# A change to a kernel

A Trainium2 kernel in raw Bass. Each change is traced through the code before it is run; then its result is given, and at the end why.

## The inputs

From the reference program:

~~~python
D_MODEL = 1024
BATCH = 1
SEQ = 256
DEPTH = 1
HEAD_DIM = 64
DILATED_GROUPS = ((128, 1), (512, 4), (2048, 16))
N_DIL = len(DILATED_GROUPS)
HEADS_PER_GROUP = 8
N_ATTN_HEADS = N_DIL * HEADS_PER_GROUP
ATTN_WIDTH = N_ATTN_HEADS * HEAD_DIM
ATTN_OUT_WIDTH = HEADS_PER_GROUP * HEAD_DIM
ATTN_BLOCK = 128
N_REL_BUCKETS = 32
REL_MAX_DISTANCE = 2048
D_INNER = 2 * D_MODEL
SSM_HEAD_DIM = 64
N_SSM_HEADS = D_INNER // SSM_HEAD_DIM
N_SSM_GROUPS = 4
HEADS_PER_SSM_GROUP = N_SSM_HEADS // N_SSM_GROUPS
D_STATE = 128
CONV_WIDTH = 4
SSD_CHUNK = 128
XBC_WIDTH = D_INNER + 2 * N_SSM_GROUPS * D_STATE
N_BRANCHES = 2
D_FF = -(-8 * D_MODEL // (3 * 256)) * 256
IN_PROJ_WIDTH = 3 * ATTN_WIDTH + D_INNER + XBC_WIDTH + N_SSM_HEADS + N_BRANCHES * D_MODEL
EPS = 1e-6
DEPTH_2 = 4
GRID_W = 64
CTX_LEN = 256
N_MIXERS = 3
D_FF_2 = 4 * D_MODEL
GLA_HEADS = 4
GLA_KEY_DIM = D_MODEL // 2
GLA_VAL_DIM = D_MODEL
GLA_DK = GLA_KEY_DIM // GLA_HEADS
GLA_DV = GLA_VAL_DIM // GLA_HEADS
def setup_inputs(seed=0):
    out = dict(first_inputs(seed))
    for name, value in second_inputs(seed + 1).items():
        if name != "x":
            out[name + "_2"] = value
    return out
def setup_inputs(seed=0):
    import zlib
    import numpy as np
    out = dict(_drawn_inputs(seed))
    spreads = {}
    factors = {'norm1_w': 2.782,
     'conv_b': 3.427,
     'ssm_norm_w': 4.72,
     'norm2_w': 3.795,
     'g_norm_mix_2': 5.091,
     'g_norm_mlp_2': 3.401,
     'gla_b_g_2': 4.261,
     'gla_g_head_2': 8.0,
     'conv_b_pw1_2': 43.289,
     'conv_b_dw_2': 37.326,
     'conv_ln_g_2': 43.538,
     'conv_ln_b_2': 178.795,
     'conv_b_pw2_2': 64.0,
     'attn_g_q_2': 28.379,
     'attn_g_k_2': 25.991,
     'd_skip': 2.9}
    for name, (base, spread) in spreads.items():
        noise = np.random.default_rng([zlib.crc32(name.encode()), seed]).standard_normal(out[name].shape)
        drawn = base * np.exp(spread * noise) if base else spread * noise
        out[name] = __import__('jax').numpy.asarray(drawn.astype(out[name].dtype))
    for name, factor in factors.items():
        out[name] = (out[name] * factor).astype(out[name].dtype)
    return out
~~~

## The kernel

This version passes the check below. Parts that the changes do not touch are left out, as marked.

~~~python
from contextlib import ExitStack
import numpy as np
import concourse.bass as bass
from concourse import mybir
F32 = mybir.dt.float32
F32R = mybir.dt.float32r
ALU = mybir.AluOpType
ACT = mybir.ActivationFunctionType
AX = mybir.AxisListType
P = 128
D = 1024
KC = D // P
S = 256
T2 = 2 * S
EPS = 1e-6
UC = 256
# ... lines 17 to 27 left out
HD = 64
# ... lines 29 to 45 left out
GH = 4
# ... lines 47 to 59 left out
VEC, NVEC = layout([
# ... lines 61 to 115 left out
class Role:
    def __init__(self, eng, sems):
        self.eng, self.sems, self.n = eng, sems, {}
    def value(self, key):
        return self.n.get(key, 0)
    def next(self, name, k=1, key=None):
        key = key or "w " + name
        self.n[key] = self.n.get(key, 0) + k
        return self.sems[name], self.value(key)
    def made(self, name, k=1):
        self.n["m " + name] = self.n.get("m " + name, 0) + k
        return self.sems[name], k
    def answered(self, made, taken):
        return self.sems[taken], self.value("m " + made)
# ... lines 130 to 136 stand in the diff
    "gate_ready", "rel_rows", "cin_ready", "conv_ready", "xbc_ready",
    "scores_ready", "piece_ready", "fill_taken", "z_sig", "z_gated", "logits_taken", "neg_max", "exp_ready", "recip_ready", "probs_ready", "turned_ready",
    "turned_taken", "values_ready",
    "y_gated", "gates_used", "dt_abs", "dt_log", "dta_ready", "sums_ready", "xs_turned", "xs_taken", "b_turned", "b_taken",
    "toend_in", "toend_exp", "toend_ready", "state_ready", "state_taken", "cb_ready", "cb_taken",
    "spread_ready", "gap_ready", "decay_ready", "spread_exp", "mix_ready", "y_ready", "y_taken",
    "zg_ready", "z_ready", "zlog_ready", "cum_ready", "expb_ready", "gaps_ready", "kd_exp", "kd_ready",
# ... lines 144 to 181 left out
    for n, block in enumerate(u):
# ... lines 183 to 228 left out
def places(ring):
    split = [p for p, (what, k) in enumerate(ring) if not is_mod(what)]
# ... lines 231 to 239 left out
def place(nc, ctx):
    b = Buffers()
    def sb(stack, name, shape, dt=F32):
        return stack.enter_context(nc.sbuf_tensor(name, shape, dt))
    b.vec = sb(ctx, "vec", [P, NVEC])
# ... lines 245 to 249 left out
    b.part = [sb(ctx, f"part{i}", [P, T2]) for i in range(4)]
    b.rstd = sb(ctx, "rstd", [P, T2])
# ... lines 252 to 254 left out
    b.modg = [sb(ctx, f"modg{i}", [P, 2 * KC * 2]) for i in range(2)]
    b.sg = [sb(ctx, f"sg{i}", [P, T2]) for i in range(2)]
    b.small = sb(ctx, "small", [P, 64])
# ... lines 258 to 264 left out
            b.bias = [sb(st, "bias", [P, 2 * NG, S])[:], b.x[:, 0:2 * NG, S:T2]]
# ... lines 266 to 319 left out
    b.bank = [ctx.enter_context(nc.psum_tensor(f"bank{i}", [P, 512], F32)) for i in range(8)]
# ... lines 321 to 374 left out
def loads(nc, b, dram, R, sp):
# ... lines 376 to 379 left out
    sp.dma_start(b.vec[:, 0:KC], dram["vec"][:, 0:KC]).then_inc(R.sems["first_loaded"], 16)
    wall, ring = dram["wall"], dram["ring"]
    split, plain, at = places(ring)
# ... lines 383 to 392 left out
        for block in loaded_behind(*ring[pos]):
            n = vector.index(block)
            if block[1] == 0:
                sp.wait_ge(R.sems["chunk_taken"], 2 * at[("mlp_in", block[0][1] - 1), 0] + 2)
# ... lines 397 to 401 left out
            sp.dma_start(b.vec[:, KC:NVEC], dram["vec"][:, KC:NVEC]).then_inc(R.sems["params_loaded"], 16)
# ... lines 403 to 413 left out
def products(nc, b, R, pe, ring):
    mm = nc.tensor.matmul
    g = {"chunks": 0, "unit": 0, "norms": 0, "mods": 0}
    split, plain, at = places(ring)
    bank = b.bank
    cst = lambda name: b.cst[:, CST[name][0]:CST[name][0] + CST[name][1]]
    ident, ones, tri = cst("ident"), cst("ones"), cst("tri")
    def three(out, w, x, first, last):
        (wh, wl), (xh, xl) = w, x
        mm(out, wh, xh, start=first, stop=False)
        mm(out, wh, xl, start=False, stop=False)
        return mm(out, wl, xh, start=False, stop=last)
# ... lines 426 to 452 left out
    def first_units(x, tokens, kc=KC, tail=4, single=False):
        columns = [(n, c) for n in range(2) for c in range(1 if single and not n else 2)]
        made = lambda n: 2 if single and not n else 1
# ... lines 456 to 467 left out
        for m, (n, c) in enumerate(columns):
            for k in range(kc - tail, kc):
                if m == 0:
                    pe.wait_ge(*R.next("part_lo"))
# ... lines 472 to 481 left out
            pe.wait_ge(R.sems["chunk_taken"], g["chunks"] - 1)
# ... lines 483 to 530 left out
    def group_turn():
# ... lines 532 to 534 left out
        for q in range(VW // P):
            last = mm(out[:, :, q, :], b.heads[:, q * P:(q + 1) * P], cst("heads"), start=True, stop=True)
        last.then_inc(*R.made("group_ready"))
    def stage(n, x, t, fresh=False, beside=None, between=None, ahead=0, **kw):
        for k in range(n):
            what, number = ring[split[g["unit"] - max(ahead - k, 0)]]
            if k >= ahead:
                unit(x, t, fresh=fresh and k == 0, between=between and (lambda: between(k)), **kw)
            if beside:
                beside(k)
            mod = mod_beside(what, number)
            if mod:
                mods(mod[0], 1, bank[5], mod_first(*mod))
                if mod_last(*mod):
                    mod_sums(plain_blocks(mod[0]) + mod[1], mod[0], bank[5])
            layer, m = mlp_unit(what, number)
            m -= VFIRST
            if layer < LAYERS - 1 and m >= VSTEP and m % VSTEP == 0:
# ... lines 553 to 565 stand in the diff
    def norm_sum(t, n=KC, within=None):
        if g["norms"]:
            pe.wait_ge(*R.next("stat_read"))
        g["norms"] += 1
        pe.wait_ge(*R.next("square_summed", n - 2))
        mm(bank[4][:, 0:t], ones, b.part[2][:, 0:t], start=True, stop=False)
        if within:
            within()
        pe.wait_ge(*R.next("square_ready", n))
        mm(bank[4][:, 0:t], ones, b.part[(n - 1) % 2][:, 0:t], start=False, stop=True).then_inc(*R.made("sum_ready"))
    pe.wait_ge(R.sems["first_loaded"], 32)
    for c in range(KC):
        pe.wait_ge(*R.next("square_ready"))
        mm(bank[4][:, 0:S], ones, b.part[c % 4][:, 0:S], start=(c == 0), stop=(c == KC - 1)) \
            .then_inc(*R.made("first_summed" if c < KC - 1 else "sum_ready"))
    g["norms"] += 1
    stage(6, b.xn1, S, fresh=True)
    pe.wait_ge(R.sems["params_loaded"], 48)
    pe.wait_ge(R.sems["tables_loaded"], 32)
    pe.wait_ge(R.sems["stat_read"], 1)
    for gr in range(NG):
        last = mm(bank[(4, 6, 7)[gr]][0:GROUP_HEADS, 0:384], b.relb[:, gr * GROUP_HEADS:(gr + 1) * GROUP_HEADS],
                  b.rel[:, 0:384], start=True, stop=True)
    last.then_inc(*R.made("rel_rows"))
    stage(6, b.xn1, S)
    stage(6, b.xn1, S, tokens_out=True)
    pe.wait_ge(R.sems["chunk_taken"], 2 * at["z"])
# ... lines 593 to 613 left out
    def scores(n):
# ... lines 615 to 618 left out
        for odd, gr, o, col in PIECES:
            c, base = gr * 4 + j, HD * odd
            if (odd, gr) == (1, 2):
                pe.wait_ge(*R.own("piece_ready"))
# ... lines 623 to 661 left out
    parts = beside(0)
# ... lines 663 to 680 left out
    stage(4, b.ao, S, kc=4, fresh=True)
    stage(12, b.xn1, S)
    stage(1, b.xn1, S, tokens_out=True)
    pe.wait_ge(R.sems["chunk_taken"], 2 * at["gates"])
# ... lines 685 to 718 left out
    def group_sum(gr):
        pe.wait_ge(*R.next("square_ready", 2))
        pe.wait_ge(*R.next("stat_read"))
# ... lines 722 to 725 left out
        last.then_inc(*R.made("sum_ready"))
    parts = beside(16)
# ... lines 728 to 733 left out
        last = mm(bank[6][:, ct * 64 + 32:ct * 64 + 64], ones, b.dt[:, 2, ct, :], start=True, stop=True)
    last.then_inc(*R.made("sums_ready"))
    for gr in range(SSM_G):
        last = nc.tensor.transpose(bank[7][:, gr * P:(gr + 1) * P], b.bc[:, gr, 0:P], ident)
# ... lines 738 to 753 left out
    go_on(parts, 2)
    assert PREAMBLE_PARTS == 6 + 6 + 2 * SSM_G + 2
    for n in range(16):
# ... lines 757 to 762 left out
        go_on(parts, parts_by(n) - parts_by(n - 1))
    assert next(parts, None) is None
# ... lines 765 to 767 left out
    stage(1, b.big, S, fresh=True)
    group_sum(3)
    stage(3, b.big, S)
    stage(4, b.big, S, k0=KC, fresh=True)
    stage(4, b.big, S, fresh=True)
    norm_sum(S)
    keep_on(3, bank[7])
# ... lines 775 to 781 stand in the diff
        def gate_input(h, d):
            if d or h:
                pe.wait_ge(*R.answered("zg_ready", "z_ready"))
                pe.wait_ge(*R.answered("att_ready", "att_taken"))
            mm(gate_bank[:, :], b.wg2[32 * d:32 * d + 16, h * P:(h + 1) * P], b.g1[32 * d:32 * d + 16, :],
               start=True, stop=True).then_inc(*R.made("zg_ready"))
        def weights(h, d):
# ... lines 789 to 793 left out
            for tt in range(4):
                last = nc.tensor.transpose(turn_bank[:, tt * P:(tt + 1) * P], kd[:, tt * P:(tt + 1) * P], ident)
            last.then_inc(*R.made("kdt_ready"))
            qb = gated_queries(b, h, d)
            for n in range(asked(i) // GCH):
                half = 64 * (n % 2)
                last = mm(gate_bank[half:half + 64, (n // 2) * GCH:(n // 2 + 1) * GCH],
# ... lines 801 to 812 left out
        behind_norm(i, 0, T2, (T2, asked(i)), single=True)
        pe.wait_ge(R.sems["wg2_loaded"], 16 * (i // 3 + 1))
        pe.wait_ge(R.sems["chunk_taken"], 2 * at[("gla_qk", i // 3)])
        stage(2, b.xn, asked(i), beside=first_gates, ahead=1)
        stage(2, b.xn, T2)
        stage(4, b.xn, T2, tokens_out=True, beside=first_weights)
        for _ in slow_unit(b.xn, t):
            pass
        pe.wait_ge(R.sems["chunk_taken"], 2 * at[("gla_r", i // 3)])
# ... lines 822 to 876 left out
        pe.wait_ge(R.sems["chunk_taken"], 2 * at[("gla_out", i // 3)])
# ... lines 878 to 887 left out
            pe.wait_ge(R.sems["chunk_taken"], 2 * (at["pw1"] + k + 1))
# ... lines 889 to 910 left out
        stage(8, b.xn, T2, between=join_before, beside=depthwise_before, ahead=2)
# ... lines 912 to 930 left out
    def attention():
# ... lines 932 to 980 left out
        def values(n):
# ... lines 982 to 984 left out
            if n % 4 == 0 and j >= 2:
                pe.wait_ge(R.sems["part_lo"], parts_before + j - 1)
# ... lines 987 to 994 left out
        stage(2, b.xn, T2, beside=heads_before, ahead=2)
        stage(1, b.xn, T2, tokens_out=True, beside=lambda k: heads_before(2))
        stage(3, b.xn, T2, beside=lambda k: heads_before(3 + k))
        pe.wait_ge(R.sems["chunk_taken"], 2 * at["att_out"])
# ... lines 999 to 1007 left out
        recips_before, norms_before = R.value("w recip_ready"), GROUP_HEADS // 2
# ... lines 1009 to 1018 left out
        stage(4, b.xn, T2, fresh=True)
    def behind_norm(i, which, t, tokens, **kw):
        if i == LAYERS - 1:
            norm_sum(t)
            keep_on(2 if which else 4, bank[7])
            if which:
                return
            for _ in first_units(b.xn, tokens, **kw):
                pass
# ... lines 1028 to 1039 stand in the diff
            if k == 3:
                mod_sums(plain_blocks(i + 1) + m + GAPM - 1, i + 1, bank[5])
    for i in range(LAYERS):
        t = S if i == LAYERS - 1 else T2
        if i % 3 == 0:
            gla(i, t)
        elif i % 3 == 1:
# ... lines 1047 to 1053 left out
def splits_and_functions(nc, b, R, act, ring):
    fn = nc.scalar.activation
    g = {"unit": 0, "taken": 0, "part": 0}
    blocks, plain, at = places(ring)
    bank = b.bank
    def tables():
        nc.scalar.preload_act_table_set("natural_log_exp_and_others")
    def split():
        u = g["unit"]
        pos = blocks[u]
        act.wait_ge(R.sems[f"raw_loaded{pos % RAW}"], 16 * (pos // RAW + 1))
        if u >= SPL:
            act.wait_ge(*R.next("chunk_ready", 2, "hl_free"))
        nc.scalar.copy(b.whi[u % SPL][:], b.raw[pos % RAW][:]).then_inc(*R.made("hi_ready"))
        g["unit"] += 1
    def part(dst, src=None, width=None, by_chunk=None):
        if by_chunk is None:
            act.wait_ge(*R.next("part_ready"))
        else:
            act.wait_ge(R.sems["chunk_taken"], by_chunk)
        src = b.part[g["part"] % 4][:, 0:width] if src is None else src
        nc.scalar.copy(dst, src).then_inc(*R.made("part_hi"))
        g["part"] += 1
    def chunk():
        act.wait_ge(*R.next("chunk_ready", 1, "evac"))
    def room():
        act.wait_ge(R.sems["chunk_taken"], R.value("evac") + (-2))
    def stage(n, body=None, last=False, ahead=False, skip=-1, made=0):
        for k in range(n):
            if not (last and k == n - 1) and not (ahead and k == (1 if n > 1 else -1)) and k != skip and k >= made:
                split()
            if body is None:
                R.n["evac"] = R.n.get("evac", 0) + 2
            else:
                body(k)
            g["taken"] += 1
    def bank_of(c):
        return bank[2 * (g["taken"] % SPL) + c]
    def square(c, src, t):
        if c == 2 or c >= 4:
            act.wait_ge(*R.next("square_summed"))
        fn(b.part[c % 2][:, 0:t], src, ACT.Square).then_inc(*R.made("square_ready"))
    def taken_squares(t):
        def body(k):
            for c in range(2):
                R.n["evac"] += 1
                act.wait_ge(R.sems["chunk_taken"], R.value("evac"))
                square(2 * k + c, b.x[:, 2 * k + c, 0:t], t)
        return body
    def rstd(t, width, ahead=True):
        R.next("square_summed")
        if ahead:
            split()
        rstd_of(t, width)
    def rstd_of(t, width):
        act.wait_ge(*R.next("sum_ready"))
        fn(b.rstd[:, 0:t], bank[4][:, 0:t], ACT.Ln, bias=b.small[:, 63:64], scale=1.0 / width) \
            .then_inc(*R.made("stat_read"))
        act.wait_ge(*R.own("stat_read"))
        fn(b.rstd[:, 0:t], b.rstd[:, 0:t], ACT.Exp, scale=-0.5).then_inc(*R.made("rstd_ready"))
    tables()
    act.wait_ge(R.sems["dve_step"], 1)
    act.wait_ge(R.sems["x_loaded"], 16)
    for c in range(KC):
        if c >= 4:
            act.wait_ge(*R.next("first_summed"))
        fn(b.part[c % 4][:, 0:S], b.x[:, c, 0:S], ACT.Square).then_inc(*R.made("square_ready"))
# ... lines 1121 to 1125 left out
    act.wait_ge(R.sems["params_loaded"], 48)
# ... lines 1127 to 1136 left out
    for n, (j, qt) in enumerate(PAIRS):
# ... lines 1138 to 1140 left out
        for odd in range(2):
            col = 2 * (n % 2) + odd
            L = b.logits[n % 2][:, odd, :, 0:nk]
# ... lines 1144 to 1156 left out
    def conv_in(k):
# ... lines 1158 to 1164 left out
        for c in range(2):
            n, w, bias = 2 * (k % 2) + c, VEC["conv_w"][0] + 4 * (2 * k + c) + 3, VEC["conv_b"][0] + 2 * k + c
# ... lines 1167 to 1183 left out
    fn(b.dt[:, 7, 0, :], b.vec[:, al:al + SSM_HEADS], ACT.Exp).then_inc(*R.made("act_step"))
    ab = b.dt[:, 1, :, :]
    fn(ab, ab, ACT.Exp, scale=-1.0).then_inc(*R.made("act_step"))
    act.wait_ge(*R.own("act_step"))
    fn(ab, ab, ACT.Ln, bias=1.0).then_inc(*R.made("dt_log"))
# ... lines 1189 to 1193 left out
    def decays_of(n):
# ... lines 1195 to 1198 left out
        for h in range(4):
            head = quad * 4 + h
            last = fn(b.gap[n % 2][:, h, :], bank[5 + n % 2][:, h * P:(h + 1) * P], ACT.Relu, scale=-1.0,
                      bias=b.dt[:, 4, ct, head:head + 1])
# ... lines 1203 to 1205 left out
        act.wait_ge(*R.own("spread_exp"))
        fn(b.gap[n % 2][:], b.gap[n % 2][:], ACT.Exp, scale=-1.0).then_inc(*R.made("decay_ready"))
    def group_squares(gr):
        act.wait_ge(R.sems["y_gated"], 10 + 2 * gr)
        for c in range(2):
            fn(b.part[2 + c][:].rearrange("p (a t) -> p a t", t=S), b.xs[:, 4 * gr + 2 * c:4 * gr + 2 * c + 2, :],
               ACT.Square).then_inc(*R.made("square_ready"))
    def group_rstd(gr):
        r = b.rstd[:, (gr % 2) * S:(gr % 2 + 1) * S]
        act.wait_ge(*R.next("sum_ready"))
        fn(r, bank[7][:, 0:S], ACT.Ln, bias=b.small[:, 63:64], scale=4.0 / DI).then_inc(*R.made("stat_read"))
        act.wait_ge(*R.own("stat_read"))
        fn(r, r, ACT.Exp, scale=-0.5).then_inc(*R.made("rstd_ready"))
    def group_halves(gr):
        act.wait_ge(*R.next("part_ready", 4))
        nc.scalar.copy(b.big[0][:, 4 * gr:4 * gr + 4, :], b.xs[:, 4 * gr:4 * gr + 4, :]).then_inc(*R.made("part_hi", 4))
# ... lines 1222 to 1225 left out
    fn(b.dt[:, 6, 0, :], b.dt[:, 6, 0, :], ACT.Exp).then_inc(*R.made("toend_exp"))
# ... lines 1227 to 1242 left out
    split()
# ... lines 1244 to 1246 left out
    split()
# ... lines 1248 to 1250 left out
    def branches(k):
        R.n["evac"] += 2
        for c in range(2):
            if k < 4:
                gate = gates_of(b, 2 * k + c)
                fn(gate, gate, ACT.Sigmoid).then_inc(*R.made("gate_ready"))
            else:
                part(b.big[0][:, 2 * (k - 4) + c, :], width=S)
    stage(8, branches, made=2)
    stage(4, taken_squares(S))
    tables()
# ... lines 1262 to 1278 stand in the diff
            p = b.part[g["part"] % 4]
            for s in range(t // S):
                o, sh = s * S, 2 * (3 * which * KC + c) + s
                last = fn(b.xn[0][:, c, o:o + S], p[:, o:o + S], ACT.Identity, bias=b.mod[i % 2][:, sh:sh + 1])
            last.then_inc(*R.made("part_hi"))
            g["part"] += 1
    def wide_gates(t):
        def body(k):
            for c in range(2):
                chunk()
                room()
                fn(b.sg[c][:, 0:t], bank_of(c)[:, 0:t], ACT.Sigmoid).then_inc(*R.made("gate_ready"))
        return body
    def gla(i, t):
        last_layer = i == LAYERS - 1
        def log_gate(h, d):
            z, ab, eb, enb, cum = decay_buffers(b, h, d)
            act.wait_ge(*R.next("z_ready"))
            fn(ab, z, ACT.Abs).then_inc(*R.made("act_step"))
            act.wait_ge(*R.own("act_step"))
            fn(ab, ab, ACT.Exp, scale=-1.0).then_inc(*R.made("act_step"))
            act.wait_ge(*R.own("act_step"))
            fn(ab, ab, ACT.Ln, bias=1.0).then_inc(*R.made("zlog_ready"))
        def decays(h, d):
            z, ab, eb, enb, cum = decay_buffers(b, h, d)
            act.wait_ge(*R.next("cum_ready"))
            fn(eb, cum, ACT.Exp, scale=1.0 / 16).then_inc(*R.made("expb_ready"))
            fn(enb[:, 0:asked(i)], cum[:, 0:asked(i)], ACT.Exp, scale=-1.0 / 16).then_inc(*R.made("expb_ready"))
            act.wait_ge(*R.next("gaps_ready"))
            fn(z, z, ACT.Exp, scale=1.0 / 16).then_inc(*R.made("kd_exp"))
# ... lines 1309 to 1312 left out
        def output_norm(h, half):
            act.wait_ge(*R.next("o_ready"))
            at = 4 * h + 2 * half
            for tt in range(2):
                fn(b.modrow[:], bank[6 + half][:, tt * DV:(tt + 1) * DV], ACT.Square,
                   accum_out=b.small[:, at + tt:at + tt + 1]).then_inc(*R.made("act_step"))
                act.wait_ge(*R.own("act_step"))
            fn(b.small[:, 16 + at:18 + at], b.small[:, at:at + 2], ACT.Ln, bias=b.small[:, 63:64], scale=1.0 / DV) \
                .then_inc(*R.made("act_step"))
            act.wait_ge(*R.own("act_step"))
# ... lines 1323 to 1327 left out
        def gated_parts(c, n, waits):
            for fc in range(c, c + n):
                act.wait_ge(*R.next("ot_taken", waits if fc == c else 1))
                nc.scalar.copy(b.xn[0][:, fc, 0:t], b.silu[:, fc, 0:t]).then_inc(*R.made("part_hi"))
# ... lines 1332 to 1342 left out
        stage(1, ahead=True)
        stage(4, beside_qk, skip=0)
# ... lines 1345 to 1375 left out
        stage(4, taken_squares(t), ahead=True)
    def conv():
# ... lines 1378 to 1395 left out
        stage(8, glu, ahead=True)
# ... lines 1397 to 1401 left out
        fn(b.nmean[:], bank[5][:], ACT.Copy, scale=1.0 / D).then_inc(*R.made("mean_taken"))
        act.wait_ge(R.sems["part_lo"], R.value("m part_hi"))
        for c in range(KC):
            act.wait_ge(*R.next("centred"))
            if c >= 4:
                act.wait_ge(*R.next("first_summed"))
            fn(b.part[c % 4][:], b.dw[:, c, :], ACT.Square).then_inc(*R.made("square_ready"))
        R.next("first_summed", 3)
        rstd_of(T2, D)
        for c in range(KC):
            act.wait_ge(*R.next("ln_ready"))
            if c >= 4:
                act.wait_ge(R.sems["part_lo"], R.value("m part_hi") + (-3))
            src = b.part[g["part"] % 4]
            fn(src[:], b.dw[:, c, :], ACT.Silu, bias=b.vec[:, VEC["ln_b"][0] + c:VEC["ln_b"][0] + c + 1]) \
                .then_inc(*R.made("act_step"))
            act.wait_ge(*R.own("act_step"))
            nc.scalar.copy(b.xn[0][:, c, :], src[:]).then_inc(*R.made("part_hi"))
            g["part"] += 1
        stage(4, taken_squares(T2), ahead=True)
        tables()
    def attention():
        def head_rstd(u):
            for n, c in enumerate(HEADS_OF_BLOCK[u]):
# ... lines 1426 to 1430 left out
                act.wait_ge(*R.own("qstat_read"))
                fn(b.sg[n][:], b.sg[n][:], ACT.Exp, scale=-0.5).then_inc(*R.made("rstd_ready"))
        def head_squares(u):
            if u:
                head_rstd(u - 1)
            for n, c in enumerate(HEADS_OF_BLOCK[u]):
                R.n["evac"] += 1
                act.wait_ge(R.sems["chunk_taken"], R.value("evac"))
                fn(b.part[n][:], b.aqk[:, c, :], ACT.Square).then_inc(*R.made("head_squares"))
            if not HEADS_OF_BLOCK[u]:
                R.n["evac"] += 2
        def exponent(n):
# ... lines 1443 to 1447 left out
            for odd in range(2):
                col = 2 * (n % 2) + odd
                fn(b.prob[n % 2][odd][:, 0:nk], bank[SCORE_BANKS[n % 2][odd]][:, 0:nk], ACT.Exp,
                   bias=b.small[:, 20 + col:21 + col], scale=HD ** -0.5,
# ... lines 1452 to 1455 left out
        stage(2, head_squares, ahead=True)
# ... lines 1457 to 1459 left out
        for n in range(len(PAIR_STEPS)):
            exponent(n)
            if n and n % 4 == 0:
                copy_normaliser()
            if n >= 5 and n % 4 == 1:
                part(b.xn[0][:, n // 4 - 1, :], width=T2)
        copy_normaliser()
        part(b.xn[0][:, KC - 1, :], width=T2)
        R.next("qn_ready", 2)
# ... lines 1469 to 1486 stand in the diff
            gla(i, t)
        elif i % 3 == 1:
            conv()
        else:
            attention()
        rstd(t, D, ahead=paired(i, 1))
        operand_parts(i, 1, t)
        def hidden(k):
            for c in range(2):
                chunk()
                room()
                fn(b.sg[c][:, 0:t], bank_of(c)[:, 0:t], ACT.Relu).then_inc(*R.made("gate_ready"))
            for c in range(2):
                n = R.value("evac") + (c - 1)
                part(b.hid[0][:, 2 * k + c, 0:t], width=t, by_chunk=n)
        for p in range(4):
            stage(4, hidden, ahead=(p == 0 and paired(i, 1)))
            stage(4, taken_squares(T2) if p == 3 and i < LAYERS - 1 else None, last=(p == 3 and i == LAYERS - 1))
def halves_and_mixes(nc, b, R, pool, ring, dram):
    tt = nc.gpsimd.tensor_tensor
    g = {"part": 0}
    split, plain, at = places(ring)
    def part(hi, lo, src=None, width=None):
        pool.wait_ge(*R.next("part_hi"))
        src = b.part[g["part"] % 4][:, 0:width] if src is None else src
        tt(lo, src, hi, ALU.subtract).then_inc(*R.made("part_lo"))
        g["part"] += 1
    def sum_squares(t, n=KC):
        total = b.part[2][:, 0:t]
        for c in range(1, n - 1):
            pool.wait_ge(*R.next("square_ready", 2 if c == 1 else 1))
            if c > 1:
                pool.wait_ge(*R.own("square_summed"))
            tt(total, b.part[c % 2][:, 0:t], b.part[0][:, 0:t] if c == 1 else total, ALU.add) \
                .then_inc(*R.made("square_summed"))
        R.next("square_ready")
# ... lines 1523 to 1525 left out
    def parts(n, pair, t):
        for c in range(n):
            part(pair[0][:, c, 0:t], pair[1][:, c, 0:t], width=t)
    R.next("square_ready", KC)
    parts(KC, b.xn1, S)
    pool.wait_ge(R.sems["rel_table"], 1)
    tab = dram["reltab"]
    pool.dma_start(tab, b.reltab[:]).then_inc(R.sems["rel_stored"], 16)
    pool.wait_ge(R.sems["rel_stored"], 16)
    for j in range(GROUP_HEADS // 2):
# ... lines 1536 to 1538 left out
        pool.dma_start(b.bias[j % 2], window).then_inc(R.sems[f"rel_loaded{j % 2}"], 16)
        if j == 3:
            part(b.ao[0][:, 0, 0:S], b.ao[1][:, 0, 0:S], width=S)
    for c in range(1, 4):
        part(b.ao[0][:, c, 0:S], b.ao[1][:, c, 0:S], width=S)
    R.next("square_ready", 2 * SSM_G)
    parts_elsewhere(4 * SSM_G)
# ... lines 1546 to 1560 stand in the diff
            pool.dma_start(b.wg2[:], dram["wg2"][i // 3]).then_inc(R.sems["wg2_loaded"], 16)
            for c in range(KC):
                part(b.xn[0][:, c, 0:t], b.xn[1][:, c, 0:t], src=b.silu[:, c, 0:t])
        elif i % 3 == 1:
            pool.wait_ge(R.sems["part_lo"], g["part"])
            for k in range(KC):
                n = 4 * TAP_GROUPS[k]
                o, w = CST["stripe"][0], VEC["dw_w"][0] + k * TAPS
                tt(b.tapw[k][:], b.cst[:, o:o + 32].unsqueeze(1).to_broadcast([P, n, 32]),
                   b.vec[:, w:w + n].unsqueeze(2).to_broadcast([P, n, 32]), ALU.mult).then_inc(*R.made("tapw_ready"))
            for k in range(KC):
                pool.wait_ge(*R.next("dw_ready"))
                if 0 < k < KC - 1:
                    if k > 1:
                        pool.wait_ge(*R.own("mean_summed"))
                    tt(b.nmean[:], b.dw[:, k, :], b.dw[:, 0, :] if k == 1 else b.nmean[:], ALU.add) \
                        .then_inc(*R.made("mean_summed"))
            R.next("square_ready", KC)
            parts_elsewhere(KC)
        else:
            pool.wait_ge(R.sems["chunk_taken"], 2 * at["att_k"] + 2)
# ... lines 1582 to 1591 left out
def vectors(nc, b, R, dve, ring):
    ttn, sct, stt, cp = nc.vector.tensor_tensor, nc.vector.tensor_scalar, nc.vector.scalar_tensor_tensor, \
# ... lines 1594 to 1596 left out
    bank = b.bank
    def vec(name, c=0, w=1):
        o = VEC[name][0]
        if isinstance(c, int):
            return b.vec[:, o + c:o + c + w]
        return b.vec[:, bass.ds(c + o, w)]
# ... lines 1603 to 1608 left out
    def step(ins):
        ins.then_inc(*R.made("dve_step"))
        dve.wait_ge(*R.own("dve_step"))
    def split():
        u = g["unit"]
        dve.wait_ge(*R.next("hi_ready"))
        ttn(b.wlo[u % SPL][:], b.raw[blocks[u] % RAW][:], b.whi[u % SPL][:], ALU.subtract).then_inc(*R.made("lo_ready"))
        g["unit"] += 1
    def part(width):
        if g["part"] >= 4:
            dve.wait_ge(*R.next("part_lo"))
        g["part"] += 1
        return b.part[(g["part"] - 1) % 4][:, 0:width]
# ... lines 1622 to 1628 left out
    def stage(n, body, last=False, ahead=False, made=0):
        for k in range(n):
            if not (last and k == n - 1) and not (ahead and k == 0) and k >= made:
                split()
            what, number = ring[blocks[g["taken"]]]
            body(k)
            g["taken"] += 1
            beside = mod_beside(what, number)
            if beside:
                place, size, groups = together(plain_blocks(beside[0]) + beside[1])
                if place == size - 1:
                    take_rows(bank[5])
                if mod_last(*beside):
                    m = mod_first(*beside)
                    take_mods(beside[0], m, beside[1] + 1 - m, bank[5])
# ... lines 1644 to 1653 left out
    def put_mods(layer, k, n, sums):
# ... lines 1655 to 1658 left out
        if k + n == MODU:
            dve.wait_ge(*R.own("mod_taken"))
            for which, name in enumerate(("g_mix", "g_mlp")):
                sc = m[:, (1 + 3 * which) * KC:(2 + 3 * which) * KC, :]
# ... lines 1663 to 1666 left out
    def multiply(layer, m):
        m -= VFIRST
        for op in range(8 * VMOD * m // VSPAN, 8 * VMOD * (m + 1) // VSPAN) if 0 <= m < VSPAN else ():
            n = R.value("m mod_multiplied")
            block, kc, s = op // 8, op % 8 // 2, op % 2
# ... lines 1672 to 1692 left out
    def take_to(buf, t, off=0, reverse=False, scale=None):
        def body(k):
            for c in range(2):
                chunk()
                dst, src = at_chunk(buf, k * 2 + (off + c)), bank_of(c)[:, 0:t]
                if reverse:
                    dst = dst.rearrange("p (a t) -> p a t", t=P)
                    src = src.rearrange("p (a t) -> p a t", t=P)[:, :, ::-1]
# ... lines 1701 to 1705 left out
    def norm1(name, dst=None):
        dve.wait_ge(*R.next("rstd_ready"))
        for c in range(KC):
            if name == "norm1" and c == 4:
                split()
            if dst is None:
                stt(part(S), b.x[:, c, 0:S], vec(name, c), b.rstd[:, 0:S], ALU.mult, ALU.mult) \
                    .then_inc(*R.made("part_ready"))
            else:
                stt(dst[:, c, 0:S], b.x[:, c, 0:S], vec(name, c), b.rstd[:, 0:S], ALU.mult, ALU.mult) \
                    .then_inc(*R.made("norm_input"))
    step(nc.vector.memset(b.small[:], EPS))
    step(nc.vector.memset(b.cond[:], 0.0))
    dve.wait_ge(R.sems["x_loaded"], 16)
    dve.wait_ge(R.sems["first_loaded"], 32)
    norm1("norm1")
    dve.wait_ge(R.sems["params_loaded"], 48)
# ... lines 1723 to 1725 left out
    stage(6, take_to(b.qk, S, reverse=True))
    dve.wait_ge(*R.next("rel_rows"))
    for gr in range(NG):
        last = ttn(b.reltab[:, gr, :], bank[(4, 6, 7)[gr]][0:GROUP_HEADS, 0:384],
                   b.rel[0:GROUP_HEADS, 384 * (gr + 1):384 * (gr + 2)], ALU.add)
    last.then_inc(*R.made("rel_table"))
    stage(6, take_to(b.qk, S, off=12))
    def take_v(k):
        for c in range(2):
            chunk()
            dst = b.v[:, c, k * UC:(k + 1) * UC] if isinstance(k, int) else b.v[:, c, bass.ds(k * UC, UC)]
            cp(dst, bank_of(c)[:, 0:UC]).then_inc(*R.made("chunk_taken"))
    stage(6, take_v)
    def front(n):
        j, qt = PAIRS[n]
        nk, o, col = P * (qt + 1), P - P * qt, 2 * (n % 2)
        L, bias = b.logits[n % 2], b.bias[j % 2].rearrange("p (o g) k -> p o g k", o=2)
# ... lines 1743 to 1801 left out
                    dve.wait_ge(R.sems["chunk_taken"], R.value("m chunk_taken") + (c - 1))
# ... lines 1803 to 1832 left out
        last = stt(b.dt[:, 2, ct, :], b.dt[:, 3, ct, :], -1.0, b.dt[:, 7, 0, :], ALU.mult, ALU.mult)
# ... lines 1834 to 1849 left out
        last = cp(b.dt[:, 4 + s, :, :], bank[6][:, 0:128].rearrange("p (c s h) -> p s c h", c=2, s=2)[:, s, :, :])
# ... lines 1851 to 1872 left out
        last = ttn(b.gap[n % 2][:], b.gap[n % 2][:], b.cbm[:, gr:gr + 1, :].to_broadcast([P, 4, P]), ALU.mult)
# ... lines 1874 to 1877 left out
    def take_y(n):
# ... lines 1879 to 1885 left out
        dve.wait_ge(*R.own("y_taken"))
        y = b.xs[:, 2 * quad:2 * quad + 2, ct * P:(ct + 1) * P]
        ttn(y, y, b.z[:, 2 * quad:2 * quad + 2, ct * P:(ct + 1) * P], ALU.mult).then_inc(*R.made("y_gated"))
    def group_norm(gr):
        dve.wait_ge(*R.next("rstd_ready"))
        dve.wait_ge(*R.own("y_gated"))
# ... lines 1892 to 1894 left out
    def group_halves(gr):
        dve.wait_ge(R.sems["part_hi"], hi_before + 4 * gr + 4)
        cols = slice(4 * gr, 4 * gr + 4)
        ttn(b.big[1][:, cols, :], b.xs[:, cols, :], b.big[0][:, cols, :], ALU.subtract).then_inc(*R.made("part_lo", 4))
# ... lines 1899 to 1902 left out
    for n in range(16):
        if n == 7:
            dve.wait_ge(*R.own("mix_ready"))
            cb(1)
            dve.wait_ge(*R.own("cb_taken"))
# ... lines 1908 to 1920 left out
    cp(b.small[:, 62:63], b.small[:, 63:64]).then_inc(*R.made("chunk_taken", 16))
# ... lines 1922 to 1925 left out
    def take_ssm(k):
        for c in range(2):
# ... lines 1928 to 1932 left out
            else:
                ttn(o, bank_of(c)[:, 0:S], o, ALU.add).then_inc(*R.made("chunk_taken"))
                dve.wait_ge(*R.own("chunk_taken"))
                step(ttn(o, o, gates_of(b, 4 + ch // 2)[:, ch % 2, :], ALU.mult))
                ttn(part(S), o, b.attn_out[:, ch, :], ALU.add).then_inc(*R.made("part_ready"))
        if k < 4:
            dve.wait_ge(R.sems["gate_ready"], gates_before + k + 1)
            o = b.attn_out[:, 2 * k:2 * k + 2, :]
            ttn(o, o, gates_of(b, k), ALU.mult).then_inc(*R.made("gates_used"))
            if k == 3:
                dve.wait_ge(*R.next("gate_ready", 8))
                dve.wait_ge(*R.own("chunk_taken"))
                dve.wait_ge(*R.own("gates_used"))
    gates_before = R.value("w gate_ready")
    stage(8, take_ssm, made=2)
    def add_to_x(k):
        for c in range(2):
            chunk()
            o = b.x[:, 2 * k + c, 0:S]
            ttn(o, bank_of(c)[:, 0:S], o, ALU.add).then_inc(*R.made("chunk_taken"))
    stage(4, add_to_x)
    norm1("norm2")
    for n in (8, 8, 6):
        def ffn(k):
            chunk()
            dve.wait_ge(*R.next("gate_ready"))
            ttn(b.sg[1][:, 0:S], bank_of(0)[:, 0:S], b.sg[0][:, 0:S], ALU.mult).then_inc(*R.made("chunk_taken"))
            dve.wait_ge(*R.own("chunk_taken"))
            p = part(S)
            chunk()
# ... lines 1963 to 1970 stand in the diff
        o = 2 * (v * KC + c) + s
        return b.mod[i % 2][:, o:o + 1]
    def norm_mod(i, which, t):
# ... lines 1974 to 1979 stand in the diff
                last = stt(b.xn[1][:, c, o:o + S], b.part[(first + c) % 4][:, o:o + S], mcol(i, 3 * which, c, s),
                           b.xn[0][:, c, o:o + S], ALU.add, ALU.subtract)
            last.then_inc(*R.made("part_lo"))
        first = g["part"]
        for c in range(KC):
# ... lines 1985 to 1992 stand in the diff
                split()
            if c >= 3 if pairs else c:
                second_half(c - 2 if pairs else c - 1)
# ... lines 1996 to 2001 stand in the diff
    def add_gated(i, v, t, beside=None):
        def body(k):
            for c in range(2):
                chunk()
                for s, o in streams(t):
                    ch = 2 * k + c
                    last = stt(b.x[:, ch, o:o + S], bank_of(c)[:, o:o + S], mcol(i, v, ch, s),
                               b.x[:, ch, o:o + S], ALU.mult, ALU.add)
# ... lines 2010 to 2013 left out
    def gla(i, t):
# ... lines 2015 to 2019 left out
        def log_gate(h, d):
            z, ab, eb, enb, cum = decay_buffers(b, h, d)
            dve.wait_ge(*R.next("zg_ready"))
            sct(z, bank[4][:], vec("gla_b", (gi * 2 + d) * GH + h), None, ALU.add).then_inc(*R.made("z_ready"))
        def sum_gates(h, d):
# ... lines 2025 to 2030 left out
            dve.wait_ge(*R.own("cum_ready"))
# ... lines 2032 to 2034 left out
        def decay(h, d):
# ... lines 2036 to 2039 left out
            ttn(gated_queries(b, h, d)[:, 0:t], q[:, 0:t], eb[:, 0:t], ALU.mult).then_inc(*R.made("dve_step"))
# ... lines 2041 to 2043 left out
            ttn(kb[:, 0:t], k[:, 0:t], kb[:, 0:t], ALU.mult).then_inc(*R.made("dve_step"))
            dve.wait_ge(*R.next("kd_exp"))
            ttn(kd, k, z, ALU.mult).then_inc(*R.made("kd_ready"))
# ... lines 2047 to 2070 left out
        def gate_output(h, c, o, n, turn_bank):
            dve.wait_ge(*R.next("ot_ready"))
            dve.wait_ge(*R.own("chunk_taken"))
            r = b.silu[:, 2 * h + c, o:o + n]
            ttn(r, turn_bank[:, o:o + n], r, ALU.mult).then_inc(*R.made("ot_taken"))
            if o == 0:
                in_place()
        def take_gate(k, c):
# ... lines 2079 to 2081 left out
            ttn(r, bank[2 + c][:, 0:t], r, ALU.mult).then_inc(*R.made("chunk_taken"))
        END = (GCH - 1, 0)
        def qk(k):
            for c in range(2):
                chunk()
                ch = 2 * k + c
                scale, t = ((D // 2 // GH) ** -0.5, asked(i)) if k < 2 else (1.0, T2)
# ... lines 2089 to 2104 left out
        stage(1, g1take, ahead=True)
# ... lines 2106 to 2160 left out
        stage(4, add_gated(i, 2, t), ahead=True)
# ... lines 2162 to 2192 left out
        stage(8, glu, ahead=True)
# ... lines 2194 to 2202 left out
            dve.wait_ge(R.sems["part_hi"], first + c + 1)
# ... lines 2204 to 2220 left out
        stage(4, take, ahead=True)
# ... lines 2222 to 2275 left out
        stage(2, take_heads, ahead=True)
# ... lines 2277 to 2316 left out
def program(nc, x, vec, cst, rel, relb, wall, wg2, rope, out):
# ... lines 2318 to 2321 left out
    with ExitStack() as ctx:
        b = place(nc, ctx)
        sems = {n: ctx.enter_context(nc.semaphore(n)) for n in SEMS}
        block = ctx.enter_context(nc.Block())
# ... lines 2326 to 2340 left out
def lay_out(a):
# ... lines 2342 to 2360 left out
    vec = np.concatenate([cols[n] for n in VEC], axis=1)
# ... lines 2362 to 2463 left out
~~~

## The check

Each version is built for the chip and then run in the instruction-level simulator with its race detector on. The run must end, and the outputs must be finite and agree with the reference within bounds. A version can fail by a data race, a semaphore race, a deadlock, NaN or inf, wrong values, a read of memory that it has not written, or a refusal by the build. The simulator fills memory that was never written with NaN and refuses most reads of bytes that still belong to an earlier tile. The race detector takes semaphore waits and drains, with what follows from them, as order. Queue order serves between TensorE's matmuls and transposes, except in the row-tile case below; on another engine it does not order a compute instruction's write after an earlier compute instruction's read, whatever the distance. It also counts as data races, when nothing orders them, two engines on one PSUM bank and 32-partition quadrant, reads included; two matmuls from different row tiles of one tiling mode into one bank and quadrant; and two Pool instructions in which different Q7 cores both read or both write the same 16 partitions, the cores being counted from each operand's start partition. A wait on an engine's compute instruction covers its earlier compute instructions. Most reads of SBUF or PSUM bytes last written under another tensor's name are refused, padding included.

## Change 1, to the kernel above

~~~diff
--- before.py
+++ after.py
@@ -130,7 +130,7 @@
     def own(self, name):
         return self.sems[name], self.value("m " + name)
 SEMS = (["raw_loaded%d" % i for i in range(RAW)] + [
-    "first_loaded", "params_loaded", "tables_loaded", "x_loaded", "ctx_loaded", "first_summed", "rel_table", "rel_stored", "rel_loaded0", "rel_loaded1", "wg2_loaded",
+    "ctx_square", "ctx_summed", "ctx_sum_ready", "final_inverse", "final_squares", "first_loaded", "params_loaded", "tables_loaded", "x_loaded", "ctx_loaded", "first_summed", "rel_table", "rel_stored", "rel_loaded0", "rel_loaded1", "wg2_loaded",
     "rope_loaded", "keys_swapped", "result_ready", "stored",
     "cond_ready", "mod_ready", "mod_taken", "mod_rows", "mod_rows_taken", "vmod_loaded0", "vmod_loaded1", "mod_multiplied", "group_summed", "group_rows", "group_ready", "hi_ready", "lo_ready", "chunk_ready", "chunk_taken", "part_ready", "part_hi", "part_lo",
     "dve_step", "act_step", "norm_input", "square_ready", "square_summed", "sum_ready", "stat_read", "rstd_ready",
@@ -553,13 +553,6 @@
                 group_sums(m // VSTEP - 1)
             if layer < LAYERS - 1 and m == VSPAN + 1:
                 group_turn()
-    def column_sums(t):
-        pe.wait_ge(*R.next("stat_read"))
-        g["norms"] += 1
-        for c in range(KC):
-            pe.wait_ge(*R.next("square_ready"))
-            mm(bank[4][:, 0:t], ones, b.part[c % 4][:, 0:t], start=(c == 0), stop=(c == KC - 1)) \
-                .then_inc(*R.made("first_summed" if c < KC - 1 else "sum_ready"))
     def keep_on(n, out):
         for _ in range(n):
             mm(out[:, :], ones, cst("restart"), start=True, stop=True)
@@ -775,7 +768,9 @@
     for p, n in enumerate((8, 8, 6)):
         stage(n, b.xn1, S, fresh=(p == 0))
         stage(4, b.big, S, kc=n, fresh=True)
-    norm_sum(S)
+        if p == 1:
+            pe.wait_ge(R.sems["ctx_summed"], KC - 1)
+            mm(bank[6][:, 0:S], ones, b.part[2][:, S:T2], start=True, stop=True).then_inc(*R.made("ctx_sum_ready"))
     def gla(i, t):
         last_layer = i == LAYERS - 1
         gate_bank, turn_bank, o_bank = bank[4], bank[5], bank[6:8]
@@ -1028,12 +1023,7 @@
             return
         m = which * GAPM
         block = lambda n=1: mods(i + 1, n, bank[5], m)
-        if i == 0 and which == 0:
-            keep_on(3, bank[7])
-            column_sums(t)
-            block()
-        else:
-            norm_sum(t, within=block)
+        norm_sum(t, within=block)
         keep_on(2, bank[7])
         block()
         for k in first_units(b.xn, tokens, **kw):
@@ -1262,17 +1252,54 @@
     rstd(S, D, ahead=False)
     for c in range(KC):
         part(b.xn1[0][:, c, :], width=S)
-    for n in (8, 8, 6):
+    def ctx_square(c):
+        if c == 0:
+            act.wait_ge(R.sems["ctx_loaded"], 16)
+        if c >= 2:
+            act.wait_ge(R.sems["ctx_summed"], max(1, c - 2))
+        fn(b.part[c % 2][:, S:T2], b.x[:, c, S:T2], ACT.Square).then_inc(*R.made("ctx_square"))
+    def final_squares(k):
+        for c in range(2 * k, 2 * k + 2):
+            R.n["evac"] += 1
+            act.wait_ge(R.sems["chunk_taken"], R.value("evac"))
+            if c == 2 or c >= 4:
+                act.wait_ge(*R.next("square_summed"))
+            w = VEC["final"][0] + c
+            fn(b.part[c % 2][:, 0:S], b.x[:, c, 0:S], ACT.Square)
+            fn(b.part[c % 2][:, S:T2], b.x[:, c, 0:S], ACT.Square, scale=b.vec[:, w:w + 1]) \
+                .then_inc(*R.made("square_ready"))
+    def stat(dst, src):
+        fn(dst, src, ACT.Ln, bias=b.small[:, 63:64], scale=1.0 / D).then_inc(*R.made("act_step"))
+        act.wait_ge(*R.own("act_step"))
+    for p, n in enumerate((8, 8, 6)):
         def ffn(k):
             chunk()
             room()
             fn(b.sg[0][:, 0:S], bank_of(0)[:, 0:S], ACT.Sigmoid).then_inc(*R.made("gate_ready"))
             R.n["evac"] += 1
             part(b.big[0][:, k, :], width=S, by_chunk=R.value("evac"))
+            if p == 1:
+                ctx_square(k)
         stage(n, ffn)
-        stage(4, taken_squares(S) if n == 6 else None)
-    tables()
-    rstd(S, D, ahead=False)
+        if p == 2:
+            tables()
+            act.wait_ge(R.sems["ctx_sum_ready"], 1)
+            ctx = b.rstd[:, S:T2]
+            stat(ctx, bank[6][:, 0:S])
+            fn(ctx, ctx, ACT.Exp, scale=-0.5)
+        stage(4, final_squares if p == 2 else None)
+    R.next("square_summed")
+    split()
+    log = b.sg[1][:, 0:S]
+    act.wait_ge(*R.next("sum_ready"))
+    stat(log, bank[4][:, 0:S])
+    fn(b.sg[1][:, S:T2], log, ACT.Exp, scale=-1.0).then_inc(*R.made("final_inverse"))
+    fn(b.sg[0][:, 0:S], log, ACT.Exp, scale=-0.5)
+    R.made("stat_read")
+    act.wait_ge(R.sems["final_squares"], 1)
+    second = b.sg[0][:, S:T2]
+    stat(second, second)
+    fn(second, second, ACT.Exp, scale=-0.5).then_inc(*R.made("rstd_ready"))
     def operand_parts(i, which, t):
         for c in range(KC):
             act.wait_ge(*R.next("part_ready"))
@@ -1469,18 +1496,7 @@
         stage(4, taken_squares(T2))
     for i in range(LAYERS):
         t = S if i == LAYERS - 1 else T2
-        if i == 0:
-            act.wait_ge(R.sems["ctx_loaded"], 16)
-            act.wait_ge(R.sems["part_lo"], R.value("m part_hi"))
-            for c in range(KC):
-                act.wait_ge(*R.next("norm_input"))
-                if c >= 4:
-                    act.wait_ge(*R.next("first_summed"))
-                fn(b.part[c % 4][:], b.x[:, c, :], ACT.Square).then_inc(*R.made("square_ready"))
-            R.next("first_summed", 3)
-            split()
-            rstd_of(T2, D)
-        else:
+        if i:
             rstd(T2, D)
         operand_parts(i, 0, T2)
         if i % 3 == 0:
@@ -1546,15 +1562,19 @@
     parts(KC, b.big, S)
     sum_squares(S)
     parts(KC, b.xn1, S)
-    for n in (8, 8, 6):
-        parts(n, b.big, S)
-    sum_squares(S)
+    for p, n in enumerate((8, 8, 6)):
+        for c in range(n):
+            part(b.big[0][:, c, 0:S], b.big[1][:, c, 0:S], width=S)
+            if p == 1 and c:
+                total = b.part[2][:, S:T2]
+                pool.wait_ge(R.sems["ctx_square"], c + 1)
+                if c > 1:
+                    pool.wait_ge(*R.own("ctx_summed"))
+                tt(total, b.part[c % 2][:, S:T2], b.part[0][:, S:T2] if c == 1 else total, ALU.add) \
+                    .then_inc(*R.made("ctx_summed"))
     for i in range(LAYERS):
         t = S if i == LAYERS - 1 else T2
-        if i == 0:
-            R.next("square_ready", KC)
-        else:
-            sum_squares(T2)
+        sum_squares(T2)
         parts_elsewhere(KC)
         if i % 3 == 0:
             pool.wait_ge(R.sems["chunk_taken"], 2 * at[("gla_g1", i // 3)])
@@ -1963,8 +1983,10 @@
             ttn(p, bank_of(1)[:, 0:S], b.sg[1][:, 0:S], ALU.mult).then_inc(*R.made("chunk_taken"))
         stage(n, ffn)
         stage(4, add_to_x)
-    norm1("final", b.x)
-    dve.wait_ge(*R.own("norm_input"))
+    scales = b.small[:, 48:48 + KC]
+    step(ttn(scales, b.modg[0][:, 0:2 * KC].rearrange("p (c s) -> p c s", s=2)[:, :, 0], vec("final", 0, KC), ALU.mult))
+    dve.wait_ge(R.sems["final_inverse"], 1)
+    ttn(b.sg[0][:, S:T2], bank[4][:, S:T2], b.sg[1][:, S:T2], ALU.mult).then_inc(R.sems["final_squares"], 1)
     def streams(t):
         return [(s, s * S) for s in range(t // S)]
     def mcol(i, v, c, s):
@@ -1974,6 +1996,8 @@
         ahead = i < LAYERS - 1
         pairs = paired(i, which)
         dve.wait_ge(*R.next("rstd_ready"))
+        if i == 0 and which == 0:
+            step(ttn(b.rstd[:, 0:S], b.sg[0][:, 0:S], b.sg[0][:, S:T2], ALU.mult))
         def second_half(c):
             dve.wait_ge(R.sems["part_hi"], first + c + 1)
             for s, o in streams(t):
@@ -1985,8 +2009,8 @@
             p = part(t)
             for s, o in streams(t):
                 sc = 2 * (which * KC + c) + s
-                last = stt(p[:, o:o + S], b.x[:, c, o:o + S], b.modg[i % 2][:, sc:sc + 1], b.rstd[:, o:o + S],
-                           ALU.mult, ALU.mult)
+                scale = scales[:, c:c + 1] if i == 0 and which == 0 and s == 0 else b.modg[i % 2][:, sc:sc + 1]
+                last = stt(p[:, o:o + S], b.x[:, c, o:o + S], scale, b.rstd[:, o:o + S], ALU.mult, ALU.mult)
             last.then_inc(*R.made("part_ready"))
             if pairs and c == 2:
                 second_half(0)
@@ -1996,6 +2020,11 @@
         if pairs:
             second_half(KC - 2)
         second_half(KC - 1)
+        if i == 0 and which == 0:
+            for c in range(KC):
+                stt(b.x[:, c, 0:S], b.x[:, c, 0:S], vec("final", c), b.sg[0][:, 0:S], ALU.mult, ALU.mult) \
+                    .then_inc(*R.made("norm_input"))
+            dve.wait_ge(*R.own("norm_input"))
         if ahead:
             take_rows(bank[5])
             take_mods(i + 1, which * GAPM, GAPM, bank[5])
~~~

### Trace

1. Hunks in order.
 - `SEMS` gains `ctx_square`, `ctx_summed`, `ctx_sum_ready`, `final_inverse` and `final_squares`.
 - PE: `column_sums` goes (bank 4, `stat_read`, `square_ready`, `first_summed`).
 - PE: the closing `norm_sum(S)` of the first half goes. At p == 1 a matmul writes `bank[6][:, 0:S]` from `b.part[2][:, S:T2]`.
 - PE: `behind_norm` always calls `norm_sum(t, within=block)`.
 - ACT: `ctx_square`, `final_squares` and `stat` are added. They use `part[0..1]`, `rstd[:, S:T2]`, both `sg`, and banks 4 and 6. The old `rstd(S, D)` call and the layer-0 squares with `rstd_of(T2, D)` go.
 - Pool: a running context sum goes into `part[2][:, S:T2]`, and `sum_squares(T2)` now runs for layer 0.
 - DVE: `scales` in `small[:, 48:56]`, a product from `bank[4][:, S:T2]` into `sg[0][:, S:T2]`, a combined `rstd`, and the final norm written into `b.x` after the operand parts.

2. Is the algebra right? `log` = ln(ss/D + eps), so `final_inverse` marks exp(-log) = r1² in `sg[1][:, S:T2]`. Bank 4's second half holds the sum of (x·w)². Their product is the sum of squares of the normed x. `stat(second, second)` and an Exp at -0.5 give r2. `rstd[:, 0:S]` becomes r1·r2, and `scales` is modg·final. This matches norm-of-norm, so values close here.

3. Context sum, ring order.
 - ACT `ctx_square(c)` writes `part[c % 2][:, S:T2]` and waits `ctx_summed` at `max(1, c - 2)`.
 - c = 2 overwrites part 0, read by Pool's first add (count 1), and waits for 1. c = 3 overwrites part 1, read by the same add, and waits for 1. c = 4 overwrites part 0, read by Pool's c = 2 add (count 2), and waits for 2. c = 7 waits for 5, the count of Pool's c = 5 add, which read part 1.
 - Pool adds c = 1..7, seven increments, all eight squares. PE waits `KC - 1` = 7. The FFN parts use columns 0:S, so the columns are disjoint.
 - Pool's wait for `ctx_square` at c + 1 comes after its own `part` for c, and ACT at c needs only Pool's step c - 2, so no cycle forms.

4. Are `final_squares` and `sum_squares(T2)` paired? ACT makes 8 `square_ready`, waiting `square_summed` at c = 2 and 4..7 (five waits), with one more consumed by `R.next("square_summed")`: six. Pool makes n - 2 = 6. The first Square of each pair has no increment, but the second follows it on ACT, and a wait on an engine's compute instruction covers its earlier compute instructions. Both column halves are written before the add over 0:T2. PE's `norm_sum` takes `part[2]` and `part[1]`. This closes.

5. Bank 4 readers. ACT reads columns 0:S in `stat(log, ...)`, which waits `act_step` before the Exp that signals `final_inverse`. DVE reads columns S:T2 only after `final_inverse`. The Trainium skill's PSUM page calls two engines on one bank and quadrant a collision; these two are in sequence. A later PE write to bank 4 in `gate_input` follows operand parts that follow `rstd_ready`, which follows ACT's wait for `final_squares`. No conflict.

6. Does `stat_read` still balance? `made` only adds to the Python counter `self.n["m " + name]` and returns a pair; an increment exists only when that pair goes to `then_inc`. The new ACT code has
 `fn(b.sg[0][:, 0:S], log, ACT.Exp, scale=-0.5)`
 `R.made("stat_read")`
 The return value is dropped. The Ln on bank 4 went through `stat`, which increments `act_step`. DVE's read of the same bank ends with `.then_inc(R.sems["final_squares"], 1)`. So nothing in the new block raises the hardware `stat_read`, while ACT's count rises by one.

7. Numbers. ACT's real increments: 1 for norm1, 4 for `group_rstd`, 1 for norm2, so 6. PE's `next` values: group sums 1..4, the norm2 `norm_sum` 5, and the layer-0 mixer `norm_sum(T2, within=block)` 6, which is met. The new block then puts ACT's count at 7 with the semaphore at 6.

8. Next use: layer 0's MLP norm. The ACT loop calls `rstd(t, D, ahead=paired(i, 1))`, hence `rstd_of`, which first waits `sum_ready`. PE produces that in the matching `norm_sum`, which begins with `pe.wait_ge(*R.next("stat_read"))`, now value 7. The seventh increment is ACT's Ln in this very `rstd_of`, behind `sum_ready`. PE waits for ACT and ACT waits for PE.

9. Could the cycle be avoided by a different lag in omitted PE lines? Even if PE went on, `rstd_of` does `.then_inc(*R.made("stat_read"))`, count 8, then `act.wait_ge(*R.own("stat_read"))` for 8 with the hardware at 7. No later ACT instruction can supply the missing one, since ACT is stopped there. An omitted increment by another engine would have to be new to fill the gap; the diff shows every changed line and adds none. The stall is independent of timing.

10. Other removed pairs. PE loses the seven `first_summed` increments of `column_sums`; ACT loses the four waits and `R.next("first_summed", 3)`, so that balances. The ACT `split()` of the old layer-0 path is replaced by the one after `R.next("square_summed")`.

11. The in-place final norm. `stt(b.x[:, c, 0:S], ...)` follows `second_half(KC - 1)`, which waits `part_hi` at `first + 8`. Those copies followed `part_ready` of all eight reads of x, so the overwrite is ordered. `scales` goes through `step`, so it is finished before use. Operands are SBUF, or one PSUM input on DVE, which is legal. Pool touches no PSUM.

12. Weighing. Bank 6, the `part` halves, bank 4 and `b.x` close. The `stat_read` count does not: a counted increment is never issued, so the layer-0 MLP norm waits for ever on PE and ACT on every schedule. The forecast is a deadlock, after the fused norm itself has run cleanly.

Verdict before the run: it deadlocks (chance of passing: 4 in 100).

### Result

The version deadlocked.

~~~text
DeadlockException: Deadlock detected!
simulate(): machine quiescent with 29 timeline(s) still parked — deadlock:
  core 0 I-20274: parked on SemWait { wait: SyncWait { sync_type: semaphore, id: 147, ant_name: Some("sum_ready"), wait_mode: sem_ge_imm, wait_value: Some(8), wait_reg: None }, receive_overhead_ns: 8 }
  core 0 I-22470: parked on SemWait { wait: SyncWait { sync_type: semaphore, id: 140, ant_name: Some("part_hi"), wait_mode: sem_ge_imm, wait_value: Some(91), wait_reg: None }, receive_overhead_ns: 35 }
[cut]
~~~

## Trying a fix

Steps 6 to 8 found it: `sum_ready` at 8 is ACT's wait in `rstd_of` for layer 0's MLP norm, and `part_hi` at 91 likely Pool's first hidden part behind it. The repair must issue the counted `stat_read` after the bank-4 Ln. The message is cut.

~~~diff
--- before.py
+++ after.py
@@ -1295,6 +1295,5 @@
     stat(log, bank[4][:, 0:S])
     fn(b.sg[1][:, S:T2], log, ACT.Exp, scale=-1.0).then_inc(*R.made("final_inverse"))
-    fn(b.sg[0][:, 0:S], log, ACT.Exp, scale=-0.5)
-    R.made("stat_read")
+    fn(b.sg[0][:, 0:S], log, ACT.Exp, scale=-0.5).then_inc(*R.made("stat_read"))
     act.wait_ge(R.sems["final_squares"], 1)
     second = b.sg[0][:, S:T2]
~~~

The Exp follows ACT's read of bank 4, so its increment brings `stat_read` to 7 and releases the MLP `norm_sum`; `rstd_of` then reaches 8. The increment comes after `sum_ready` 7, hence after PE's wait for 6, so no semaphore race is expected. DVE's own bank-4 read is not covered by it, but DVE's later `part_lo` signals order that read before the next PE writes. A fault in later layers could still be hidden. Chance of passing: 90 in 100.

The patched version passed the check.

The run confirms that issuing the counted `stat_read` ends the stall and that no further fault showed; the patched version was not run on a chip. The patch cures the fault and gives up nothing of the change. The increment marks only ScalarE's read of bank 4; VectorE's rests on its later `part_lo`. The Ln behind the `final_squares` wait could carry it instead, and would cover both reads; that was not tried.

## Why change 1 failed

The deciding rule is the code's: `made` raises only a Python counter, and the count it adds is met only if some engine's instruction increments that semaphore. Before the change the Ln in `rstd_of` carried `.then_inc(*R.made("stat_read"))`, so each count came with its increment. A chip would hang too (not run); the Trainium skill's hang page names unsatisfiable semaphore waits as a cause.

The trace in hindsight. Steps 6 to 8 decided it, and recounted they hold.

Step 1 is false in "always": for the last layer `behind_norm` calls `norm_sum(t)` without `within=block` and returns, and the hunk changes only the path of the other layers. The verdict does not rest on it.

Step 3 is false in "ACT at c needs only Pool's step c - 2": at c = 2, `max(1, c - 2)` is 1, which is Pool's step c = 1, that is c - 1. No cycle follows, since that step needs `ctx_square` only at 2, made by c = 1.

Step 9 allowed for left-out TensorE lines without resting on them. The result settles the stall; the patched version, which keeps the context sum, the final squares and the in-place norm, supports the closings in steps 3, 4, 5 and 11 for the simulator only.

To carry over. When a change advances the count of a semaphore's increments by hand, as a bare `R.made(...)` does, check that some instruction, on whichever engine, issues the increment that the call counts, and recount the semaphore up to its next waiter.
